# A change to a kernel

A Trainium2 kernel in raw Bass. Each change is traced through the code before it is run; then its result is given, and at the end why.

## The inputs

From the reference program:

~~~python
D_MODEL = 1024
BATCH = 1
SEQ = 128
DEPTH = 4
DEC_BATCH = 1
DEC_SEQ = 128
PAST_LEN = 128
GRID_W = 64
N_MIXERS = 3
N_DN = (DEPTH + 2) // 3
N_SC = (DEPTH + 1) // 3
N_NA = DEPTH // 3
N_DENSE = (DEPTH + 1) // 2
N_MOE = DEPTH // 2
DN_DK = 128
DN_DV = 128
DN_HEADS = D_MODEL // DN_DK
DN_CONV = 3
DN_CHUNK = 64
SC_CONV = 3
NA_HD = 64
NA_HEADS = D_MODEL // NA_HD
WIN_H = 8
WIN_W = 16
NA_QB = WIN_W
NA_KB = 2 * WIN_W
D_FF = 2816
N_EXPERTS = 8
TOP_K = 2
D_FF_EXPERT = 1408
EPS = 1e-6
NEG_INF = -1e30
kernel_name = "hybrid_diffusion_trunk_step"
~~~

The reference program's inputs, by name, type and shape:

~~~text
x_prompt: float32 [1, 128, 1024]
x_sample: float32 [1, 128, 1024]
state_dn: float32 [1, 2, 2, 8, 128, 128]
cache_na_k: float32 [1, 1, 16, 128, 64]
cache_na_v: float32 [1, 1, 16, 128, 64]
c: float32 [1, 1024]
c_ctx: float32 [1024]
ada_w: float32 [4, 1024, 6144]
ada_b: float32 [4, 6144]
norm_mix: float32 [4, 1024]
norm_ffn: float32 [4, 1024]
dn_w_in: float32 [2, 1024, 4096]
dn_w_ab: float32 [2, 1024, 32]
dn_conv: float32 [2, 3, 3072]
dn_a_log: float32 [2, 2, 8]
dn_dt_bias: float32 [2, 2, 8]
dn_norm: float32 [2, 128]
dn_w_out: float32 [2, 1024, 1024]
sc_w_in: float32 [1, 1024, 3072]
sc_conv: float32 [1, 3, 1024]
sc_w_out: float32 [1, 1024, 1024]
na_w_qkv: float32 [1, 1024, 3072]
na_q_norm: float32 [1, 64]
na_k_norm: float32 [1, 64]
na_rpb: float32 [1, 16, 15, 31]
na_w_out: float32 [1, 1024, 1024]
ff_w_gu: float32 [2, 1024, 5632]
ff_w_down: float32 [2, 2816, 1024]
moe_router: float32 [2, 1024, 8]
moe_w_gu: float32 [2, 8, 1024, 2816]
moe_w_down: float32 [2, 8, 1408, 1024]
~~~

## The kernel

This version passes the check below. Parts that the changes do not touch are left out, as marked.

~~~python
from contextlib import ExitStack
import numpy as np
import concourse.bass as bass
from concourse import mybir
ALU = mybir.AluOpType
ACT = mybir.ActivationFunctionType
AX = mybir.AxisListType
F32 = mybir.dt.float32
P = 128
DM = 1024
KC = DM // P
T = 128
NT = 2 * T
DEPTH = 4
H = 8
# ... lines 16 to 22 stand in the diff
SLOTS = 11
SLOT = 3072
SCR = 3
LEV = 6
KIND = ["dn", "sc", "na", "dn"]
C_ID, C_ONE, C_TF, C_TB, C_BLK, C_NAM, C_LEV = 0, 128, 256, 384, 512, 640, 768
C_RK = C_LEV + LEV * 2 * P
NCONST = C_RK + NE * NE
def shape_constants():
# ... lines 32 to 42 left out
    for l in range(LEV):
        b = 1 << l
        m = ((i // (2 * b)) == (j // (2 * b))) & ((i // b) % 2 == 1) & ((j // b) % 2 == 0)
        c[:, C_LEV + 2 * l * P:C_LEV + (2 * l + 1) * P] = m
# ... lines 47 to 56 stand in the diff
            for _ in range(n):
                while ptr in held:
                    ptr = (ptr + 1) % SLOTS
                landed[ptr] += 16 * dmas
                self.slot.append(ptr)
                self.before.append(holder[ptr])
                self.arrived.append(landed[ptr])
# ... lines 64 to 70 stand in the diff
                self.scratch[l] = s0
# ... lines 72 to 80 stand in the diff
                k += 1
# ... lines 82 to 91 left out
PLAN = Plan()
DN_LAYERS = [l for l in range(DEPTH) if KIND[l] == "dn"]
def trunk(nc, a, outs):
    y_p, y_s, new_dn, new_k, new_v = outs
    with ExitStack() as ctx:
        def sb(name, shape):
            return ctx.enter_context(nc.sbuf_tensor(name, shape, F32))
        def sem(name):
            return ctx.enter_context(nc.semaphore(name))
        ring = sb("ring", [P, SLOTS, SLOT])
# ... lines 102 to 113 stand in the diff
        arow = sb("arow", [P, 32])
        sm = sb("sm", [P, 24, 32])
        ps = ctx.enter_context(nc.psum_tensor("ps", [P, 8, 512], F32))
        rpad = nc.dram_tensor("rpb_rows", (NH * 3, GRID_W * 127), F32, kind="Internal").ap()
        ident = cst[:, C_ID:C_ID + P]
        ones = cst[:, C_ONE:C_ONE + P]
# ... lines 120 to 126 left out
        def wk(off, *dims):
            n = int(np.prod(dims))
            assert off + n <= 10240
            v = work[:, off:off + n]
            if len(dims) == 1:
                return v
            names = "abcd"[:len(dims)]
            return v.rearrange("p (%s) -> p %s" % (" ".join(names), " ".join(names)),
                               **dict(zip(names, dims)))
        def scratch(l, off, *dims):
            s0 = PLAN.scratch[l]
            v = ring[:, s0:s0 + SCR, :].rearrange("p s n -> p (s n)")[:, off:off + int(np.prod(dims))]
            assert off + int(np.prod(dims)) <= SCR * SLOT
            if len(dims) == 1:
                return v
            names = "abcd"[:len(dims)]
            return v.rearrange("p (%s) -> p %s" % (" ".join(names), " ".join(names)),
                               **dict(zip(names, dims)))
        mixT = wk(0, KC, NT)
        W1, W2, W3, W4 = 2048, 4096, 6144, 8192
        xtok = wk(0, 2, DM)
# ... lines 148 to 154 stand in the diff
        y_e = wk(5120, DM)
        G_sel, G_cmb = wk(6144, 2, P), wk(6400, 2, P)
# ... lines 157 to 165 left out
        qT, kT, zT = wk(W1, KC, NT), wk(W2, KC, NT), wk(W3, KC, NT)
        vtok = wk(W4, H, 2, P)
# ... lines 168 to 176 stand in the diff
        state_out = [sem("state_out0"), sem("state_out1")]
        kv_out, y_out = sem("kv_out"), sem("y_out")
        unit_done = sem("unit_done")
        p_pro, p_ss, p_gu, p_ab, p_at = (sem("p_" + n) for n in ("pro", "ss", "gu", "ab", "at"))
        d_ae, d_ar = sem("d_ae"), sem("d_ar")
        p_l2, p_vt, p_kt, p_ct, p_fin = (sem("p_" + n) for n in ("l2", "vt", "kt", "ct", "fin"))
# ... lines 183 to 190 stand in the diff
            sem("d_" + n) for n in ("dec", "qd", "m", "u", "r0", "y", "z", "v"))
        d_loc, d_max, d_p, d_pt = (sem("d_" + n) for n in ("loc", "max", "p", "pt"))
        a_chain, a_pro, a_sq, a_rs, a_h, a_pj, a_sl, a_silu, a_l2sq, a_l2n, a_l2r, a_gate = (
            sem("a_" + n) for n in ("chain", "pro", "sq", "rs", "h", "pj", "sl", "silu", "l2sq", "l2n", "l2r", "gate"))
        a_dec, a_qe, a_t, a_o = (sem("a_" + n) for n in ("dec", "qe", "t", "o"))
        a_cp, a_exp, a_pt, a_mix = (sem("a_" + n) for n in ("cp", "exp", "pt", "mix"))
        o_z = sem("o_z")
        moe_in = [sem(f"moe_in{x}") for x in range(SLOTS)]
        moe = {n: sem(f"m_{n}") for n in
             ("p_gu", "p_tr", "p_down", "p_sc", "p_st", "p_ga", "p_ht", "p_rt",
# ... lines 201 to 207 stand in the diff
        VT0, KT0 = {0: 0, 2: 4, 3: 8}, {0: 0, 2: 2, 3: 4}
        MIX0 = {0: 0, 1: 4, 3: 8}
# ... lines 210 to 220 stand in the diff
            n = int(np.prod(dims))
            v = sm[:, i, 0:n]
            if len(dims) == 1:
                return v
            names = "abcd"[:len(dims)]
            return v.rearrange("p (%s) -> p %s" % (" ".join(names), " ".join(names)),
                               **dict(zip(names, dims)))
        DTB, EXPA, U_, BCP, MAX0, AU, EX, LN1, EB, G_, B1, BETA, GC, TG, EG, KD, NEG_EG, BKD = range(18)
        LG, CMB, MX4, GQ, SEL, MX = range(18, 24)
# ... lines 230 to 234 left out
        def S0(l): return scratch(l, 5120, 2, H, P)
        def STG(l, p): return scratch(l, 7168 + 256 * p, 2, P)
# ... lines 237 to 242 stand in the diff
        def RS(l, b): return scratch(l, (8192 if KIND[l] == "na" else 3584) + 512 * b, 512)
        def SS(p): return scratch(2, 4096 + 768 * p, 2, 384)
# ... lines 245 to 251 left out
        def _(sp):
# ... lines 253 to 255 left out
            done = [0]
            def slot_free(n):
                if PLAN.before[n] is None:
                    return
                free(*PLAN.before[n])
            def free(kind, m):
# ... lines 262 to 268 left out
                else:
                    sp.wait_ge(d_mix, 4 if m == 0 else 12)
                    for out in state_out:
                        sp.wait_ge(out, 64 if m == 0 else 128)
            def panel(n, w, n0, width):
                slot_free(n)
# ... lines 275 to 280 stand in the diff
                sp.dma_start(g, gate).then_inc(landed, 16)
                sp.dma_start(v, up).then_inc(landed, 16)
# ... lines 283 to 298 stand in the diff
                    c = it * DFE + j * P
                    ffn_unit(PLAN.slot[n0 + j], slot_in[PLAN.slot[n0 + j]],
# ... lines 301 to 303 left out
                def expert(it, j):
                    gu, dn = a["moe_w_gu"][l // 2], a["moe_w_down"][l // 2]
# ... lines 306 to 336 left out
        def _(po):
            def rows(k, r0, src):
                po.dma_start(prow[r0:r0 + src.shape[0], k, 0:src.shape[1]], src).then_inc(par_in, 16)
# ... lines 340 to 347 left out
            for j in range(3):
                rows(5, 8 * j, a["sc_conv"][0, j].rearrange("(n p) -> n p", p=P))
# ... lines 350 to 357 stand in the diff
                    .then_inc(small_in, 16)
# ... lines 359 to 407 left out
        def _(pe):
            def mm(out, lhsT, rhs, start=True, stop=True, **kw):
                return pe.matmul(out, lhsT, rhs, start=start, stop=stop, **kw)
            def arrive(n):
                pe.wait_ge(slot_in[PLAN.slot[n]], PLAN.arrived[n])
            pe.wait_ge(consts_in, 16)
            pe.wait_ge(x_in, 32)
            for b in range(4):
                for k in range(2):
                    for g in range(2):
                        c = 2 * b + k
# ... lines 419 to 456 stand in the diff
                    ins = mm(ps[:, 7, 0:NT], ones, hT[:, k, :], k == 0, k == KC - 1)
                ins.then_inc(p_ss, 1)
            def project(n, b, rhs, s=None):
                arrive(n)
                w = ring[:, PLAN.slot[n], 0:KC * 256].rearrange("p (k n) -> p k n", k=KC)
                for c in range(2):
                    for k in range(KC):
                        if s is not None and c == 0:
                            pe.wait_ge(d_h, 8 * s + k + 1)
                            pe.wait_ge(a_h, 8 * s + k + 1)
                        ins = mm(ps[:, b, c * NT:(c + 1) * NT], w[:, k, c * P:(c + 1) * P], rhs[:, k, :],
# ... lines 468 to 477 stand in the diff
                    pe.wait_ge(a_l2n, L20[l] + w - 1)
                mm(ps[:, src_bank, :], mat, SQ(l, w % 2)).then_inc(p_l2, 1)
            def deltanet(l):
                i = DN_LAYERS.index(l)
                u = PLAN.first[l]["in"]
# ... lines 483 to 489 stand in the diff
                        mm(ps[:, 6, 32 * g:32 * g + 32], hT[:, k, g * P:(g + 1) * P], wab[:, k, :],
                           k == 0, k == KC - 1)
                mm(ps[:, 6, 64:96], ones[0:1, :], arow[0:1, :]).then_inc(p_ab, 1)
                pe.wait_ge(a_sl, SL0[l] + 12)
                for m in range(4):
                    if m >= 2:
                        pe.wait_ge(d_vt, VT0[l] + m - 1)
                    for c in range(4):
                        h, g = 2 * m + c // 2, c % 2
# ... lines 499 to 506 stand in the diff
                    for c in range(4):
                        ins = pe.transpose(ps[:, 4 + m, c * P:(c + 1) * P], kT[:, 4 * m + c, 0:P], ident)
# ... lines 509 to 537 left out
                    def f(h, p, hd, X, Y, Z):
                        if lev == 0:
                            pe.wait_ge(d_qd, hd + 1)
                            pe.wait_ge(a_qe, hd + 1)
                        else:
                            pe.wait_ge(d_u, nth(hd, lev - 1))
                        for c, d, g in combos():
                            ins = pe.transpose(cols(X, c), UU(l, p)[:, c, :], ident)
                        ins.then_inc(p_t, 1)
                    return f
                def s_m(lev):
                    def f(h, p, hd, X, Y, Z):
                        pe.wait_ge(a_t, nth(hd, lev - 1))
                        for c, d, g in combos():
                            ins = mm(cols(X, c), AT(l, p)[:, c, :], TT(l, p)[:, c, :])
                        ins.then_inc(p_m, 1)
                    return f
                def s_mu(lev):
                    def f(h, p, hd, X, Y, Z):
                        pe.wait_ge(d_m, nth(hd, lev - 1))
                        for c, d, g in combos():
                            ins = mm(cols(Y, c), MM(l, p)[:, c, :], UU(l, p)[:, c, :])
                        ins.then_inc(p_mu, 1)
# ... lines 561 to 590 left out
                steps = [s_kk, s_t(0)]
                for lev in range(1, LEV):
# ... lines 593 to 601 stand in the diff
            def shortconv(l):
                u = PLAN.first[l]["in"]
                for n in range(12):
                    j, part = n // 3, n % 3
                    if n >= 2:
                        m = n - 2
                        if m % 3 == 2:
# ... lines 609 to 622 stand in the diff
                        ins = pe.transpose(ps[:, 6 + m, c * P:(c + 1) * P],
                                           kctok[:, (4 * m + c) * P:(4 * m + c + 1) * P], ident)
                    ins.then_inc(p_ct, 1)
                pe.wait_ge(a_pj, PJ0[l] + 12)
                for m in range(4):
                    if m >= 2:
                        pe.wait_ge(d_vt, VT0[l] + m - 1)
                    for c in range(4):
                        ch, g = 4 * (m % 2) + c, m // 2
# ... lines 632 to 639 stand in the diff
                    for c in range(4):
                        ins = pe.transpose(ps[:, 4 + m, c * P:(c + 1) * P], kT[:, 4 * m + c, 0:P], ident)
# ... lines 642 to 647 stand in the diff
                        pe.wait_ge(d_loc, j - 1)
# ... lines 649 to 683 left out
            done = [0]
# ... lines 685 to 799 left out
            def ffn(l):
# ... lines 801 to 827 left out
                with pe.Fori(1, revs) as it:
                    gate_up(it, 0, False)
                    down(it - 1, SLOTS - 1)
                    for j in range(1, SLOTS):
                        gate_up(it, j, False)
# ... lines 833 to 840 stand in the diff
                (experts if l % 2 else ffn)(l)
            pe.wait_ge(d_x, 8 * DEPTH)
# ... lines 843 to 848 left out
        def _(act):
            chained = [0]
            def link(ins):
                chained[0] += 1
                ins.then_inc(a_chain, 1)
# ... lines 854 to 867 stand in the diff
                f(rstd[:], rstd[:], ACT.Exp, scale=-0.5).then_inc(a_rs, 1)
# ... lines 869 to 876 stand in the diff
                n = len(srcs)
                for w in range(0, n + 2, 2):
# ... lines 879 to 884 left out
                    if w >= 2:
# ... lines 886 to 892 left out
                        for v in both:
                            act.wait_ge(a_l2n, L20[l] + v + 1)
                            f(RS(l, v % 2), RS(l, v % 2), ACT.Exp, scale=-0.5).then_inc(a_l2r, 1)
            def deltanet(l):
                i = DN_LAYERS.index(l)
                u = PLAN.first[l]["in"]
                dest = [pair(t, w) for t in (qT, kT, mixT) for w in range(4)]
# ... lines 900 to 906 stand in the diff
                            f(CB(l, w % 2).rearrange("p c g n -> p (c g) n")[:, :, 1:129], ps4(w % 2),
                              ACT.Copy).then_inc(a_pj, 1)
                        else:
                            f(pair(zT, w - 12), ps[:, w % 2, :], ACT.Silu).then_inc(a_pj, 1)
# ... lines 911 to 944 left out
                steps = [s_qe, s_dec] + [s_t(x) for x in range(LEV - 1)] + [s_o]
# ... lines 946 to 949 left out
                groups(l, [pair(mixT, m) for m in range(4)], 8, 1.0 / P,
                       lambda w: act.wait_ge(a_o, H * (i + 1)) if w == 0 else None)
            def shortconv(l):
                u = PLAN.first[l]["in"]
                for j in range(4):
# ... lines 955 to 968 stand in the diff
                def soft(j):
# ... lines 970 to 976 left out
                def expo(j):
                    p = j % 2
                    act.wait_ge(d_max, j + 1)
                    for hh in range(2):
                        for m, (x, y) in enumerate(((0, 2 * P), (2 * P, 3 * P))):
                            ins = f(SS(p)[:, hh, x:y], SS(p)[:, hh, x:y], ACT.Exp,
                                    bias=sv(MX4, 32)[:, 8 * p + 2 * m + hh:8 * p + 2 * m + hh + 1],
# ... lines 984 to 997 left out
            done = [0]
# ... lines 999 to 1062 left out
        def _(dve):
            chained = [0]
            def link(ins):
                chained[0] += 1
                ins.then_inc(d_chain, 1)
# ... lines 1068 to 1125 stand in the diff
                for tap, first in ((1, True), (0, False), (2, False)):
# ... lines 1127 to 1135 left out
            def deltanet(l):
# ... lines 1137 to 1159 left out
                for m in range(4):
                    dve.wait_ge(p_vt, VT0[l] + m + 1)
                    cp(vtok[:, 2 * m:2 * m + 2].rearrange("p h g n -> p (h g n)"), ps[:, 4 + m % 2, :]).then_inc(d_vt, 1)
                for w in range(8):
# ... lines 1164 to 1169 stand in the diff
                for g in range(2):
                    stt(sv(G_, 2, 2, H)[:, :, g, :], sv(B1, 2, 2, H)[:, :, g, :], -1.0, expa, ALU.mult, ALU.mult)
                link(ts(sv(EB, 32), sv(EB, 32), 1.0, None, ALU.add))
                dve.reciprocal(sv(BETA, 32), sv(EB, 32)).then_inc(d_gate, 1)
# ... lines 1174 to 1182 left out
                def col(k, d, g, h):
# ... lines 1184 to 1217 left out
                    def f(h, p, hd, X, Y, Z):
                        dve.wait_ge(p_m, nth(hd, lev - 1))
                        halves(ps4(X), level(lev), MM(l, p), ALU.mult).then_inc(d_m, 1)
                    return f
                def s_u(lev):
                    def f(h, p, hd, X, Y, Z):
                        dve.wait_ge(p_mu, nth(hd, lev - 1))
                        tt(UU(l, p), UU(l, p), ps4(Y), ALU.subtract).then_inc(d_u, 1)
# ... lines 1226 to 1245 left out
                steps = [s_dec, s_qd]
# ... lines 1247 to 1256 stand in the diff
                    ins = stt(t, t, par[:, 4 + l, 72:73], RS(l, m % 2), ALU.mult, ALU.mult)
                    ins.then_inc(d_l2, 1)
                    dve.wait_ge(d_l2, L20[l] + 8 + m + 1)
                    tt(t, t, pair(zT, m), ALU.mult).then_inc(d_mix, 1)
            def shortconv(l):
# ... lines 1262 to 1265 left out
                link(ins)
# ... lines 1267 to 1273 stand in the diff
                    dve.wait_ge(d_prod, j + 1)
# ... lines 1275 to 1277 left out
                    tt(mixT[:, 2 * j:2 * j + 2, :], sc_y[:, b], sc_b[:, b], ALU.mult).then_inc(d_mix, 1)
# ... lines 1279 to 1284 stand in the diff
                for m in range(4):
                    dve.wait_ge(p_vt, VT0[l] + m + 1)
                    cp(na_vtok[:, m // 2, 512 * (m % 2):512 * (m % 2) + 512], ps[:, 4 + m % 2, :]).then_inc(d_vt, 1)
                link(ts(sv(GQ, 2)[:, 1:2], par[:, 6, 0:1], sv(GQ, 2)[:, 0:1], None, ALU.mult))
                for w in range(8):
                    t = pair(qT if w < 4 else kT, w % 4)
# ... lines 1291 to 1296 stand in the diff
                def local(j):
# ... lines 1298 to 1325 left out
            done = [0]
# ... lines 1327 to 1369 left out
            def experts(l):
# ... lines 1371 to 1429 left out
                for b in range(4):
# ... lines 1431 to 1437 stand in the diff
                c0, revs = FFN0[l], DFF // DFE
# ... lines 1439 to 1446 left out
                with dve.Fori(1, revs) as it:
                    for j in range(SLOTS):
# ... lines 1449 to 1457 stand in the diff
                norm(2 * l + 1)
# ... lines 1459 to 1480 left out
~~~

## The check

Each version is built for the chip and then run in the instruction-level simulator with its race detector on. The run must end, and the outputs must be finite and agree with the reference within bounds. A version can fail by a data race, a semaphore race, a deadlock, NaN or inf, wrong values, a read of memory that it has not written, or a refusal by the build. The simulator fills memory that was never written with NaN and refuses most reads of bytes that still belong to an earlier tile.

## Change 1, to the kernel above

~~~diff
--- before.py
+++ after.py
@@ -16,7 +16,7 @@
 NH = 16
 HD = 64
 DFF, DFE, NE, TOP_K = 2816, 1408, 8, 2
-N_PAR = 12 + 8 + 3 + 4 + 2
+N_PAR = 12 + 8 + 3 + 4
 GRID_W, WIN_H, WIN_W = 64, 8, 16
 EPS = 1e-6
 NEG = -1e30
@@ -47,10 +47,29 @@
         c[:, C_LEV + (2 * l + 1) * P:C_LEV + (2 * l + 2) * P] = m.T
     c[:, C_RK:] = (np.arange(NE)[:, None] > np.arange(NE)[None, :]).reshape(-1)
     return c
+N_IN = {"dn": 16, "sc": 12, "na": 12}
+ADA_K, ADA_T = KC, 3
+ADA_N = ADA_K * ADA_T
+EARLY, GATES, CORE, NA_IN, NA_GATES = 8, 16, 48, 8, 16
+def sequence(l):
+    ada = [("ada", x) for x in range(ADA_N * DEPTH)]
+    units = [("in", i) for i in range(N_IN[KIND[l]])]
+    if l == 0:
+        units = ada[:EARLY] + units + ada[EARLY:EARLY + GATES + CORE]
+    if KIND[l] == "na":
+        late = ada[EARLY + GATES + CORE:]
+        mixed = []
+        for i, u in enumerate(units):
+            mixed.append(u)
+            if 1 <= i <= NA_IN:
+                mixed.append(late[i - 1])
+        units = mixed + late[NA_IN:]
+    return units + [("out", i) for i in range(4)]
 class Plan:
     def __init__(self):
         self.first, self.slot, self.before, self.arrived = [], [], [], []
         self.scratch, self.scratch_before, self.moe_slot, self.moe_before = {}, {}, {}, {}
+        self.ada = {}
         holder, landed, ptr, held, k = [None] * SLOTS, [0] * SLOTS, 0, [], 0
         def add(n, dmas):
             nonlocal ptr
@@ -64,7 +83,7 @@
                 holder[ptr] = ("unit", len(self.slot) - 1)
                 ptr = (ptr + 1) % SLOTS
         for l in range(DEPTH):
-            f = {}
+            f = {"in": {}, "out": {}}
             if KIND[l] != "sc":
                 s0 = ptr if ptr + SCR <= SLOTS else 0
                 held = list(range(s0, s0 + SCR))
@@ -72,9 +91,9 @@
                 kinds = [holder[x] for x in held if holder[x]]
                 self.scratch_before[l] = ("moe" if any(k == "moe" for k, _ in kinds) else
                                           max([m for _, m in kinds], default=None))
-            for name, n, d in (("ada", 16, 1), ("in", {"dn": 16, "sc": 12, "na": 12}[KIND[l]], 1), ("out", 4, 1)):
-                f[name] = len(self.slot)
-                add(n, d)
+            for name, i in sequence(l):
+                (self.ada if name == "ada" else f[name])[i] = len(self.slot)
+                add(1, 1)
             if KIND[l] != "sc":
                 for s in held:
                     holder[s] = ("scratch", k)
@@ -102,12 +121,11 @@
         xT = sb("xT", [P, KC, NT])
         hT = sb("hT", [P, KC, NT])
         cst = sb("cst", [P, NCONST])
-        par = sb("par", [P, 9, P])
-        mod = sb("mod", [P, 6 * KC, 2])
-        gsc = sb("gsc", [P, 2, KC, 2])
+        par = sb("par", [P, 8, P])
+        mods = sb("mods", [P, DEPTH, 6 * KC, 2])
+        gscs = sb("gscs", [P, DEPTH, 2, KC, 2])
         csil = sb("csil", [P, 2, KC])
         eps = sb("eps", [P, 1])
-        rstd = sb("rstd", [P, NT])
         work = sb("work", [P, 10240])
         wab = sb("wab", [P, KC, 32])
         rout = sb("rout", [P, KC, NE])
@@ -148,7 +166,7 @@
         prow = wk(2048, 9, P)
         gate_s = wk(W1, 3, NT)
         act_s = wk(W1 + 768, 3, NT)
-        ada_rows = wk(W2, 2, 384)
+        rstd = wk(W4, NT)
         h_tok = wk(0, 2, DM)
         xg = wk(2048, KC, P)
         y_sum = wk(3072, KC, NT)
@@ -168,9 +186,9 @@
         ktok = hT[:, 0:4, :].rearrange("p a b -> p (a b)").rearrange("p (h n) -> p h n", h=H)
         na_bias = wk(W3, NH, P)
         na_vtok = wk(W4, 2, DM)
-        rpb_sb = wk(W4, 127)
+        rpb_sb = wk(W4 + 512, 127)
         slot_in = [sem(f"slot_in{i}") for i in range(SLOTS)]
-        consts_in, x_in, par_in = sem("consts_in"), sem("x_in"), sem("par_in")
+        consts_in, x_in, par_in, c_in = sem("consts_in"), sem("x_in"), sem("par_in"), sem("c_in")
         small_in = sem("small_in")
         s0_in, ctx_in, rpb_in, rpb_rows, bias_in = (sem("s0_in"), sem("ctx_in"), sem("rpb_in"),
                                                     sem("rpb_rows"), sem("bias_in"))
@@ -183,8 +201,8 @@
         p_kk, p_m, p_mu, p_t, p_y, p_z, p_tz, p_o = (
             sem("p_" + n) for n in ("kk", "m", "mu", "t", "y", "z", "tz", "o"))
         p_s, p_pt, p_av = sem("p_s"), sem("p_pt"), sem("p_av")
-        d_chain, d_pro, d_mod, d_x, d_h, d_prod, d_act, d_mix, d_conv, d_l2, d_vt, d_kt, d_ct = (
-            sem("d_" + n) for n in ("chain", "pro", "mod", "x", "h", "prod", "act", "mix", "conv", "l2",
+        d_chain, d_pro, d_x, d_h, d_prod, d_act, d_mix, d_conv, d_l2, d_vt, d_kt, d_ct = (
+            sem("d_" + n) for n in ("chain", "pro", "x", "h", "prod", "act", "mix", "conv", "l2",
                                     "vt", "kt", "ct"))
         d_gate, d_fin = sem("d_gate"), sem("d_fin")
         d_dec, d_qd, d_m, d_u, d_r0, d_y, d_z, d_v = (
@@ -201,7 +219,7 @@
               "a_silu", "a_at", "a_y", "a_s", "a_xg", "a_ht", "a_lg",
               "d_act", "d_y", "d_sc", "d_gc", "d_g", "d_xg", "d_ht", "d_sel", "d_np", "d_lg")}
         ctx.enter_context(nc.allow_non_contiguous_dma("weight panels and small parameters"))
-        IN_UNITS = {"dn": 16, "sc": 12, "na": 12}
+        PE_STEPS, AT_STEP = 19, [0, 1, 3, 4, 6, 7, 9, 10, 12, 13, 15, 16, 17, 18, 18]
         PJ0 = {0: 0, 1: 16, 2: 24, 3: 36}
         SL0 = {0: 0, 3: 12}
         L20 = {0: 0, 2: 12, 3: 20}
@@ -210,11 +228,14 @@
         SMALL = {0: 48, 1: 64, 3: 112}
         FFN0 = {0: 0, 2: 22}
         FB = [0, 1, 7]
-        ROWS = [64, 64, 64, 64, 73, 24, 2, 73, 16]
+        ROWS = [64, 64, 64, 64, 73, 24, 2, 73]
         def last_in(j):
             return 3 if j >= 3 else {0: 2, 1: 2, 2: 5}[j]
         def nth(hd, k):
             return 2 * (LEV - 1) * (hd // 2) + 2 * k + hd % 2 + 1
+        def spread(pairs, x, n):
+            at = n * pairs + x
+            return (at + 1) * CORE // (n * H // 2) > at * CORE // (n * H // 2)
         def ps4(b):
             return ps[:, b, :].rearrange("p (c n) -> p c n", c=4)
         def sv(i, *dims):
@@ -237,6 +258,10 @@
         def QE(l, p): return scratch(l, 7680 + 256 * p, 2, P)
         def R0(l, p): return scratch(l, 8192 + 256 * p, 2, P)
         def VS(l, p): return scratch(l, 8704 + 256 * p, 2, P)
+        def ROWS512(l, core=False):
+            if KIND[l] == "na":
+                return scratch(l, 4096, 512)
+            return hT[:, 4:6, :].rearrange("p k n -> p (k n)") if core else scratch(l, 4608, 512)
         def CB(l, b): return scratch(l, 520 * b, 2, 2, 130)
         def CY(l, b): return scratch(l, 1040 + 512 * b, 2, NT)
         def SQ(l, b): return scratch(l, (7168 if KIND[l] == "na" else 2560) + 512 * b, 512)
@@ -275,6 +300,12 @@
                 dst = ring[:, PLAN.slot[n], 0:KC * width].rearrange("p (k n) -> p k n", k=KC)
                 sp.dma_start(dst, w[:, n0:n0 + width].rearrange("(k p) n -> p k n", p=P)) \
                     .then_inc(slot_in[PLAN.slot[n]], 16)
+            def rows(i):
+                n, l, t, k = PLAN.ada[i], i // ADA_N, i // ADA_K % ADA_T, i % ADA_K
+                slot_free(n)
+                sp.dma_start(ring[:, PLAN.slot[n], 0:2048],
+                             a["ada_w"][l, k * P:(k + 1) * P, 2048 * t:2048 * (t + 1)]) \
+                    .then_inc(slot_in[PLAN.slot[n]], 16)
             def ffn_unit(s, landed, gate, up, down):
                 g = ring[:, s, 0:KC * P].rearrange("p (k n) -> p k n", k=KC)
                 v = ring[:, s, KC * P:2 * KC * P].rearrange("p (k n) -> p k n", k=KC)
@@ -283,16 +314,17 @@
                 sp.dma_start(ring[:, s, 2 * KC * P:SLOT], down).then_inc(landed, 16)
             for l in range(DEPTH):
                 f = PLAN.first[l]
-                for i in range(16):
-                    panel(f["ada"] + i, a["ada_w"][l], 384 * i, 384)
                 w_in, w_out = {"dn": (a["dn_w_in"][l // 3], a["dn_w_out"][l // 3]),
                                "sc": (a["sc_w_in"][0], a["sc_w_out"][0]),
                                "na": (a["na_w_qkv"][0], a["na_w_out"][0])}[KIND[l]]
-                for i in range(IN_UNITS[KIND[l]]):
-                    c = 4 * (i % 3) + i // 3 if KIND[l] == "sc" else i
-                    panel(f["in"] + i, w_in, 256 * c, 256)
-                for i in range(4):
-                    panel(f["out"] + i, w_out, 256 * i, 256)
+                for name, i in sequence(l):
+                    if name == "ada":
+                        rows(i)
+                    elif name == "in":
+                        c = 4 * (i % 3) + i // 3 if KIND[l] == "sc" else i
+                        panel(f["in"][i], w_in, 256 * c, 256)
+                    else:
+                        panel(f["out"][i], w_out, 256 * i, 256)
                 n0 = f["ffn"]
                 def dense(it, j):
                     gu, dn = a["ff_w_gu"][l // 2], a["ff_w_down"][l // 2]
@@ -350,8 +382,6 @@
             for half in range(2):
                 for r, nm in enumerate(("na_q_norm", "na_k_norm")):
                     po.dma_start(prow[r:r + 1, 6, half * HD:(half + 1) * HD], a[nm]).then_inc(par_in, 16)
-            rows(8, 0, a["c_ctx"].rearrange("(n p) -> n p", p=P))
-            rows(8, 8, a["c"][0].rearrange("(n p) -> n p", p=P))
             def dn_small(j):
                 po.dma_start(wab[:], a["dn_w_ab"][j].rearrange("(k p) n -> p k n", p=P)).then_inc(small_in, 16)
                 po.dma_start(arow[0:1, 0:16], a["dn_a_log"][j:j + 1].rearrange("o d h -> o (d h)")) \
@@ -419,38 +449,28 @@
                         ins = pe.transpose(ps[:, 2 + b, (2 * k + g) * P:(2 * k + g + 1) * P],
                                            xtok[:, g, c * P:(c + 1) * P], ident)
                 ins.then_inc(p_pro, 1)
-            pe.wait_ge(par_in, 16 * N_PAR)
-            for k, r in enumerate(ROWS):
-                ins = pe.transpose(ps[:, [0, 1, 6][k // 4], (k % 4) * P:(k % 4) * P + r],
-                                   prow[0:r, k, :], ident[0:r, 0:r])
-            ins.then_inc(p_pro, 1)
-            pe.wait_ge(a_pro, 1)
-            def ada(l):
-                f = PLAN.first[l]["ada"]
-                pe.wait_ge(d_mod, l)
-                for i in range(17):
-                    if i < 16:
-                        arrive(f + i)
-                        if i >= 2:
-                            pe.wait_ge(d_ae, 16 * l + i - 1)
-                        w = ring[:, PLAN.slot[f + i], :].rearrange("p (k n) -> p k n", k=KC)
-                        for m in range(2):
-                            for j in range(4):
-                                k = 2 * j + m
-                                ins = mm(ps[32 * j:32 * j + 2, i % 2, 0:384], csil[:, :, k], w[:, k, :],
-                                         m == 0, m == 1)
-                        ins.then_inc(unit_done, 1)
-                    if i >= 1:
-                        t = i - 1
-                        pe.wait_ge(d_ae, 16 * l + t + 1)
-                        if t >= 2:
-                            pe.wait_ge(d_ar, 16 * l + t - 1)
-                        for c in range(3):
-                            ins = pe.transpose(ps[:, 6 + t % 2, c * P:(c + 1) * P],
-                                               ada_rows[:, t % 2, c * P:(c + 1) * P], ident)
-                        ins.then_inc(p_at, 1)
+            pe.wait_ge(c_in, 32)
+            pe.transpose(ps[:, 1, 0:16], prow[0:16, 8, :], ident[0:16, 0:16]).then_inc(p_pro, 1)
+            ada_next, ada_turned = [0], [0]
+            def ada_turn(tr, buf):
+                t = ada_turned[0]
+                ada_turned[0] += 1
+                pe.wait_ge(d_ae, t + 1)
+                for c in range(4):
+                    ins = pe.transpose(ps[:, tr, c * P:(c + 1) * P], buf[:, c * P:(c + 1) * P], ident)
+                ins.then_inc(p_at, 1)
+            def ada(acc, tr, buf):
+                i = ada_next[0]
+                ada_next[0] += 1
+                n, k = PLAN.ada[i], i % ADA_K
+                if k == 0 and ada_turned[0] < i // ADA_K:
+                    ada_turn(tr, buf)
+                arrive(n)
+                for q in range(4):
+                    ins = mm(ps[32 * q:32 * q + 2, acc, :], csil[:, :, k],
+                             ring[:, PLAN.slot[n], 512 * q:512 * q + 512], k == 0, k == ADA_K - 1)
+                ins.then_inc(unit_done, 1)
             def norm(s):
-                pe.wait_ge(d_ar, 16 * (s // 2 + 1))
                 for k in range(KC):
                     if k % 4 == 0:
                         pe.wait_ge(a_sq, 2 * s + k // 4 + 1)
@@ -468,10 +488,11 @@
                                  k == 0, k == KC - 1)
                 ins.then_inc(unit_done, 1)
             def out_proj(l):
+                pe.wait_ge(d_ar, ada_turned[0])
                 for i in range(4):
                     if i >= 2:
                         pe.wait_ge(d_x, 8 * l + i - 1)
-                    project(PLAN.first[l]["out"] + i, i % 2, mixT)
+                    project(PLAN.first[l]["out"][i], i % 2, mixT)
             def sums(l, w, src_bank, mat):
                 pe.wait_ge(a_l2sq, L20[l] + w + 1)
                 if w >= 2:
@@ -483,7 +504,7 @@
                 for w in range(16):
                     if w >= 2:
                         pe.wait_ge(a_pj, PJ0[l] + w - 1)
-                    project(u + w, w % 2, hT, 2 * l if w == 0 else None)
+                    project(u[w], w % 2, hT, 2 * l if w == 0 else None)
                 pe.wait_ge(small_in, SMALL[l])
                 for g in range(2):
                     for k in range(KC):
@@ -499,8 +520,14 @@
                         ins = pe.transpose(ps[:, 4 + m % 2, c * P:(c + 1) * P],
                                            mixT[:, h, g * P:(g + 1) * P], ident)
                     ins.then_inc(p_vt, 1)
+                pe.wait_ge(a_pj, PJ0[l] + 16)
                 for w in range(8):
                     sums(l, w, 2 + w % 2, ones)
+                    if l == 0:
+                        for _ in range(GATES // 8):
+                            ada(0, 1, ROWS512(l))
+                if l == 0:
+                    ada_turn(1, ROWS512(l))
                 pe.wait_ge(d_vt, VT0[l] + 4)
                 pe.wait_ge(d_l2, L20[l] + 8)
                 for m in range(2):
@@ -593,9 +620,13 @@
                     steps += [s_m(lev), s_mu(lev)] + ([s_t(lev)] if lev < LEV - 1 else [])
                 steps += [s_y, s_z, s_tz, s_o]
                 for h0 in range(0, H, 2):
-                    for step in steps:
+                    for x, step in enumerate(steps):
                         for p in range(2):
                             step(h0 + p, p, H * i + h0 + p, 2 + 2 * p, 3 + 2 * p, 6 + p)
+                        if l == 0 and spread(h0 // 2, x, len(steps)):
+                            ada(0, 1, ROWS512(l, True))
+                if l == 0:
+                    ada_turn(1, ROWS512(l, True))
                 for m in range(4):
                     sums(l, 8 + m, 2 + m % 2, ones)
                 pe.wait_ge(d_mix, MIX0[l] + 4)
@@ -609,14 +640,17 @@
                             pe.wait_ge(d_prod, m // 3 + 1)
                         else:
                             pe.wait_ge(a_pj, PJ0[l] + 2 * (m // 3) + m % 3 + 1)
-                    project(u + n, n % 2, hT, 2 * l if n == 0 else None)
+                    project(u[n], n % 2, hT, 2 * l if n == 0 else None)
                 pe.wait_ge(d_mix, MIX0[l] + 4)
             def attention(l):
                 u = PLAN.first[l]["in"]
                 for w in range(12):
                     if w >= 2:
                         pe.wait_ge(a_pj, PJ0[l] + w - 1)
-                    project(u + w, w % 2, hT, 2 * l if w == 0 else None)
+                    project(u[w], w % 2, hT, 2 * l if w == 0 else None)
+                    if 1 <= w <= NA_IN:
+                        ada(2, 3, ROWS512(l))
+                ada_turn(3, ROWS512(l))
                 pe.wait_ge(ctx_in, 32)
                 for m in range(2):
                     for c in range(4):
@@ -632,8 +666,12 @@
                         ins = pe.transpose(ps[:, 4 + m % 2, c * P:(c + 1) * P],
                                            mixT[:, ch, g * P:(g + 1) * P], ident)
                     ins.then_inc(p_vt, 1)
+                pe.wait_ge(d_ar, ada_turned[0])
                 for w in range(8):
                     sums(l, w, 2 + w % 2, blk64)
+                    for _ in range(NA_GATES // 8):
+                        ada(0, 1, ROWS512(l))
+                ada_turn(1, ROWS512(l))
                 pe.wait_ge(d_vt, VT0[l] + 4)
                 pe.wait_ge(d_l2, L20[l] + 8)
                 for m in range(2):
@@ -642,6 +680,7 @@
                     ins.then_inc(p_kt, 1)
                 pe.wait_ge(d_ct, 2)
                 pe.wait_ge(d_kt, KT0[l] + 2)
+                pe.wait_ge(d_ar, ada_turned[0])
                 def scores(j):
                     p = j % 2
                     if j >= 2:
@@ -833,8 +872,17 @@
                         down(it, j - 1)
                 down(revs - 1, SLOTS - 1, stop=True)
             for l in range(DEPTH):
-                ada(l)
                 norm(2 * l)
+                if l == 0:
+                    pe.wait_ge(a_pro, 1)
+                    for _ in range(EARLY):
+                        ada(0, 1, ROWS512(0))
+                    pe.wait_ge(par_in, 16 * N_PAR)
+                    for k, r in enumerate(ROWS):
+                        ins = pe.transpose(ps[:, 4 + k // 4, (k % 4) * P:(k % 4) * P + r],
+                                           prow[0:r, k, :], ident[0:r, 0:r])
+                    ins.then_inc(p_pro, 1)
+                    ada_turn(1, ROWS512(0))
                 {"dn": deltanet, "sc": shortconv, "na": attention}[KIND[l]](l)
                 out_proj(l)
                 norm(2 * l + 1)
@@ -854,14 +902,16 @@
                 act.wait_ge(a_chain, chained[0])
             def f(out, in_, fn, **kw):
                 return act.activation(out, in_, fn, **kw)
-            act.wait_ge(d_pro, 6)
-            f(csil[:].rearrange("p g k -> p (g k)"), par[:, 8, 0:16], ACT.Silu).then_inc(a_pro, 1)
+            act.dma_start(prow[0:8, 8, :], a["c_ctx"].rearrange("(n p) -> n p", p=P)).then_inc(c_in, 16)
+            act.dma_start(prow[8:16, 8, :], a["c"][0].rearrange("(n p) -> n p", p=P)).then_inc(c_in, 16)
+            act.wait_ge(d_pro, 5)
+            f(csil[:].rearrange("p g k -> p (g k)"), sv(LG, 16), ACT.Silu).then_inc(a_pro, 1)
             def norm(s):
                 for half in range(2):
                     if s > 0:
                         act.wait_ge(d_x, 4 * s - 2 + 2 * half)
                     else:
-                        act.wait_ge(d_pro, 6)
+                        act.wait_ge(d_pro, 4)
                     f(hT[:, 4 * half:4 * half + 4, :], xT[:, 4 * half:4 * half + 4, :], ACT.Square).then_inc(a_sq, 1)
                 act.wait_ge(p_ss, s + 1)
                 link(f(rstd[:], ps[:, 7, 0:NT], ACT.Ln, scale=1.0 / DM, bias=eps[:, 0:1]))
@@ -869,8 +919,8 @@
                 l, m = s // 2, s % 2
                 for k in range(KC):
                     act.wait_ge(d_h, 8 * s + k + 1)
-                    f(hT[:, k, P:NT], mixT[:, k, P:NT], ACT.Identity, scale=gsc[:, m, k, 1:2],
-                      bias=mod[:, 24 * m + k, 1:2]).then_inc(a_h, 1)
+                    f(hT[:, k, P:NT], mixT[:, k, P:NT], ACT.Identity, scale=gscs[:, l, m, k, 1:2],
+                      bias=mods[:, l, 24 * m + k, 1:2]).then_inc(a_h, 1)
             def group(l, w, src, scale):
                 f(SQ(l, w % 2), src, ACT.Square).then_inc(a_l2sq, 1)
             def groups(l, srcs, w0, scale, ready):
@@ -900,7 +950,7 @@
                 act.wait_ge(d_conv, 13 * i + 1)
                 for w in range(17):
                     if w < 16:
-                        act.wait_ge(unit_done, u + w + 1)
+                        act.wait_ge(unit_done, u[w] + 1)
                         if w < 12:
                             if w >= 2:
                                 act.wait_ge(d_conv, 13 * i + w)
@@ -955,14 +1005,14 @@
                     if j >= 2:
                         act.wait_ge(d_mix, MIX0[l] + j - 1)
                     for part, t in ((0, sc_b), (1, sc_c)):
-                        act.wait_ge(unit_done, u + 3 * j + part + 1)
+                        act.wait_ge(unit_done, u[3 * j + part] + 1)
                         f(t[:, j % 2].rearrange("p c n -> p (c n)"), ps[:, (3 * j + part) % 2, :],
                           ACT.Copy).then_inc(a_pj, 1)
             def attention(l):
                 u = PLAN.first[l]["in"]
                 dest = [pair(t, w) for t in (qT, kT, mixT) for w in range(4)]
                 for w in range(12):
-                    act.wait_ge(unit_done, u + w + 1)
+                    act.wait_ge(unit_done, u[w] + 1)
                     f(dest[w], ps[:, w % 2, :], ACT.Copy).then_inc(a_pj, 1)
                 groups(l, [pair(qT, w) for w in range(4)] + [pair(kT, w) for w in range(4)], 0, 1.0 / HD,
                        lambda w: act.wait_ge(a_pj, PJ0[l] + 12) if w == 0 else None)
@@ -1068,58 +1118,57 @@
                 dve.wait_ge(d_chain, chained[0])
             tt, ts, stt, cp = dve.tensor_tensor, dve.tensor_scalar, dve.scalar_tensor_tensor, dve.tensor_copy
             dve.memset(eps[:], EPS)
+            dve.memset(ps[:, 0, :], 0.0)
             for b in range(4):
                 dve.wait_ge(p_pro, b + 1)
                 cp(pair(xT, b), ps[:, 2 + b, :]).then_inc(d_pro, 1)
             dve.wait_ge(p_pro, 5)
-            dve.wait_ge(consts_in, 16)
-            for k, r in enumerate(ROWS):
-                ins = cp(par[:, k, 0:r], ps[:, [0, 1, 6][k // 4], (k % 4) * P:(k % 4) * P + r])
-            link(ins)
-            link(dve.memset(ps[:, 0:2, 0:384], 0.0))
-            ts(sv(GQ, 2)[:, 0:1], ones[:, 0:1], float(HD) ** -0.5, None, ALU.mult).then_inc(d_pro, 2)
-            def modulation(l):
-                dve.wait_ge(d_x, 8 * l)
-                for i in range(17):
-                    if i < 16:
-                        dve.wait_ge(unit_done, PLAN.first[l]["ada"] + i + 1)
-                        if i >= 2:
-                            dve.wait_ge(p_at, 16 * l + i - 1)
-                        cp(ada_rows[:, i % 2, :], ps[:, i % 2, 0:384]).then_inc(d_ae, 1)
-                    if i >= 1:
-                        t = i - 1
-                        dve.wait_ge(p_at, 16 * l + t + 1)
-                        part = ps[:, 6 + t % 2, 0:384].rearrange("p (c j m) -> p c m j", c=3, j=4)
-                        dve.tensor_reduce(mod[:, 3 * t:3 * t + 3, :], part[:, :, 0:2, :], AX.X, ALU.add) \
-                            .then_inc(d_ar, 1)
-                dve.wait_ge(d_ar, 16 * (l + 1))
-                if l == 0:
-                    dve.wait_ge(d_pro, 6)
-                link(tt(mod[:], mod[:],
-                        par[:, l, 0:48, None].to_broadcast([P, 48, 2]), ALU.add))
-                for m in range(2):
-                    ins = stt(gsc[:, m], mod[:, 24 * m + 8:24 * m + 16, :], 1.0,
-                              par[:, l, 48 + 8 * m:56 + 8 * m, None].to_broadcast([P, KC, 2]), ALU.add, ALU.mult)
-                ins.then_inc(d_mod, 1)
-                dve.wait_ge(d_mod, l + 1)
+            cp(sv(LG, 16), ps[:, 1, 0:16]).then_inc(d_pro, 1)
+            def parameters():
+                dve.wait_ge(p_pro, 6)
+                dve.wait_ge(consts_in, 16)
+                for k, r in enumerate(ROWS):
+                    ins = cp(par[:, k, 0:r], ps[:, 4 + k // 4, (k % 4) * P:(k % 4) * P + r])
+                link(ins)
+                link(ts(sv(GQ, 2)[:, 0:1], ones[:, 0:1], float(HD) ** -0.5, None, ALU.mult))
+            ada_out, ada_in = [0], [0]
+            def ada_rows(acc, buf):
+                t = ada_out[0]
+                ada_out[0] += 1
+                dve.wait_ge(unit_done, PLAN.ada[ADA_K * (t + 1) - 1] + 1)
+                cp(buf, ps[:, acc, :]).then_inc(d_ae, 1)
+            def modulation(tr):
+                i = ada_in[0]
+                ada_in[0] += 1
+                l, t = i // ADA_T, i % ADA_T
+                dve.wait_ge(p_at, i + 1)
+                new = mods[:, l, 16 * t:16 * t + 16, :].rearrange("p (q s) g -> p s q g", q=4)
+                bias = par[:, l, 16 * t:16 * t + 16].rearrange("p (q s) -> p s q", q=4)[:, :, :, None]
+                got = ps[:, tr, :].rearrange("p (s q r) -> p s q r", s=4, q=4)[:, :, :, 0:2]
+                tt(new, got, bias.to_broadcast([P, 4, 4, 2]), ALU.add).then_inc(d_ar, 1)
+                if t != 1:
+                    m = t // 2
+                    dve.wait_ge(d_ar, i + 1)
+                    link(stt(gscs[:, l, m], mods[:, l, 24 * m + 8:24 * m + 16, :], 1.0,
+                             par[:, l, 48 + 8 * m:56 + 8 * m, None].to_broadcast([P, KC, 2]), ALU.add, ALU.mult))
             def norm(s):
                 m = s % 2
                 dve.wait_ge(a_rs, s + 1)
                 for k in range(KC):
                     link(tt(mixT[:, k, :], xT[:, k, :], rstd[:], ALU.mult))
-                    ts(hT[:, k, 0:P], mixT[:, k, 0:P], gsc[:, m, k, 0:1], mod[:, 24 * m + k, 0:1],
+                    ts(hT[:, k, 0:P], mixT[:, k, 0:P], gscs[:, s // 2, m, k, 0:1], mods[:, s // 2, 24 * m + k, 0:1],
                        ALU.mult, ALU.add).then_inc(d_h, 1)
-            def residual(b, bank, col):
+            def residual(l, b, bank, col):
                 for c in range(2):
                     for g in range(2):
                         k = 2 * b + c
                         ins = stt(xT[:, k, g * P:(g + 1) * P], ps[:, bank, c * NT + g * P:c * NT + (g + 1) * P],
-                                  mod[:, col + k, g:g + 1], xT[:, k, g * P:(g + 1) * P], ALU.mult, ALU.add)
+                                  mods[:, l, col + k, g:g + 1], xT[:, k, g * P:(g + 1) * P], ALU.mult, ALU.add)
                 ins.then_inc(d_x, 1)
             def out_proj(l):
                 for i in range(4):
-                    dve.wait_ge(unit_done, PLAN.first[l]["out"] + i + 1)
-                    residual(i, i % 2, 16)
+                    dve.wait_ge(unit_done, PLAN.first[l]["out"][i] + 1)
+                    residual(l, i, i % 2, 16)
             def conv(ys, xs, ws):
                 def v(t):
                     return t.rearrange("p (g n) -> p g n", g=2)
@@ -1164,6 +1213,13 @@
                     t = pair(qT if w < 4 else kT, w % 4)
                     dve.wait_ge(a_l2r, L20[l] + w + 1)
                     stt(t, t, float(P) ** -0.5 if w < 4 else 1.0, RS(l, w % 2), ALU.mult, ALU.mult).then_inc(d_l2, 1)
+                    if l == 0:
+                        if w == 4:
+                            modulation(1)
+                        if w in (3, 7):
+                            ada_rows(0, ROWS512(l))
+                if l == 0:
+                    modulation(1)
                 dve.wait_ge(a_gate, 2 * i + 1)
                 link(tt(sv(B1, 32), sv(MAX0, 32), sv(LN1, 32), ALU.add))
                 expa = sv(EXPA, 16).rearrange("p (d h) -> p d h", d=2)
@@ -1247,10 +1303,21 @@
                 for lev in range(1, LEV):
                     steps += [s_m(lev), s_u(lev)]
                 steps += [s_y, s_z, s_v]
+                done = 0
                 for h0 in range(0, H, 2):
-                    for step in steps:
+                    for x, step in enumerate(steps):
                         for p in range(2):
                             step(h0 + p, p, H * i + h0 + p, 2 + 2 * p, 3 + 2 * p, 6 + p)
+                        if l == 0:
+                            now = sum(spread(y // PE_STEPS, y % PE_STEPS, PE_STEPS)
+                                      for y in range(PE_STEPS * (h0 // 2) + AT_STEP[x] + 1))
+                            if ada_in[0] < ada_out[0] and now > done:
+                                modulation(1)
+                            if now // ADA_K > done // ADA_K:
+                                ada_rows(0, ROWS512(l, True))
+                            done = now
+                if l == 0:
+                    modulation(1)
                 for m in range(4):
                     dve.wait_ge(a_l2r, L20[l] + 8 + m + 1)
                     t = pair(mixT, m)
@@ -1267,7 +1334,7 @@
                 for j in range(4):
                     b = j % 2
                     dve.wait_ge(a_pj, PJ0[l] + 2 * j + 2)
-                    dve.wait_ge(unit_done, u + 3 * j + 3)
+                    dve.wait_ge(unit_done, u[3 * j + 2] + 1)
                     tt(sc_cu[:, b].rearrange("p c g n -> p (c g) n")[:, :, 1:129],
                        sc_c[:, b].rearrange("p c (g n) -> p (c g) n", g=2), ps4((3 * j + 2) % 2),
                        ALU.mult).then_inc(d_prod, 1)
@@ -1279,6 +1346,8 @@
             def attention(l):
                 dve.wait_ge(bias_in, 64)
                 link(tt(na_bias, na_bias, cst[:, None, C_NAM:C_NAM + P].to_broadcast([P, NH, P]), ALU.add))
+                ada_rows(2, ROWS512(l))
+                modulation(3)
                 for m in range(2):
                     dve.wait_ge(p_ct, m + 1)
                     cp(kctxT[:, 4 * m:4 * m + 4, :].rearrange("p c n -> p (c n)"), ps[:, 6 + m, :]).then_inc(d_ct, 1)
@@ -1291,6 +1360,11 @@
                     dve.wait_ge(a_l2r, L20[l] + w + 1)
                     stt(t, t, sv(GQ, 2)[:, 1:2] if w < 4 else par[:, 6, 1:2], RS(l, w % 2),
                         ALU.mult, ALU.mult).then_inc(d_l2, 1)
+                    if w == 4:
+                        modulation(1)
+                    if w in (3, 7):
+                        ada_rows(0, ROWS512(l))
+                modulation(1)
                 for m in range(2):
                     dve.wait_ge(p_kt, KT0[l] + m + 1)
                     cp(ktok_na[:, 512 * m:512 * m + 512], ps[:, 4 + m, :]).then_inc(d_kt, 1)
@@ -1431,7 +1505,7 @@
                     for k in (2 * b, 2 * b + 1):
                         for g in range(2):
                             t = slice(g * P, (g + 1) * P)
-                            ins = stt(xT[:, k, t], y_sum[:, k, t], mod[:, 40 + k, g:g + 1], xT[:, k, t],
+                            ins = stt(xT[:, k, t], y_sum[:, k, t], mods[:, l, 40 + k, g:g + 1], xT[:, k, t],
                                       ALU.mult, ALU.add)
                     ins.then_inc(d_x, 1)
             def ffn(l):
@@ -1449,9 +1523,12 @@
                         unit(it, j, False)
                 dve.wait_ge(unit_done, PLAN.first[l]["ffn"] + SLOTS * revs)
                 for b in range(4):
-                    residual(b, 2 + b, 40)
+                    residual(l, b, 2 + b, 40)
             for l in range(DEPTH):
-                modulation(l)
+                if l == 0:
+                    parameters()
+                    ada_rows(0, ROWS512(0))
+                    modulation(1)
                 norm(2 * l)
                 {"dn": deltanet, "sc": shortconv, "na": attention}[KIND[l]](l)
                 out_proj(l)
~~~

### Trace

1. Hunks in order.
- N_PAR drops by 2. `sequence(l)` replaces the fixed unit order. The plan stores `f["in"]` and `f["out"]` as dicts plus `self.ada`.
- `par` shrinks to 8 rows. `mods` and `gscs` become per layer. `rstd` moves to work offset 8192, and `rpb_sb` moves to 8704.
- `c_in` is new and `d_mod` goes. `PE_STEPS` and `AT_STEP` are new, as are `spread` and `ROWS512`.
- SP loads `rows(i)`. Pool drops the two c rows, and ACT issues them on `c_in`.
- PE: `ada(acc, tr, buf)` uses banks 0/1 in layer 0 and 2/3 then 0/1 in layer 2, with turns signalled by `p_at`. It is interleaved into the sums, the core steps and the projections.
- ACT: csil is read from `sv(LG,16)`. Scale and bias come from `gscs`/`mods`.
- DVE: memset of bank 0, `parameters`, `ada_rows` and `modulation` are interleaved. `residual` takes l.

2. Do plan order and PE order agree, given that `unit_done` counts plan indices? There are 96 ada units. Layer 0 plans ada 0..7, in 0..15, ada 8..71 and out 0..3. PE issues 8 early, 16 projections, 2 per `sums` over 8 trips (8..23), then the core units, then out. Layer 2 interleaves one after each of w=1..8, then issues 16 in the sums, which matches `1 <= i <= NA_IN` and `late[NA_IN:]`. The orders agree if the core issues 48.

3. Prologue. DVE memsets bank 0 and copies banks 2..5 and then bank 1, so `d_pro` reaches 5. ACT waits 5 and increments `a_pro`; PE waits `a_pro` before the first ada into bank 0, so the zeros precede it. `p_pro` 5 is the c transpose and 6 the parameter transposes in banks 4 and 5, whose x copies are finished by then. The bank 0 memset also covers the partitions the four 2-row outputs never write, so `cp(buf, ps[:, acc, :])` reads only written bytes. `prow` (2048..3199) underlies `qT`, but ACT's write of qT follows `unit_done` of the first projection, which follows the transposes on PE. Good.

4. Does norm(0) order with modulation? PE `ada_turn` waits `d_ae` 1; DVE `ada_rows` waits `unit_done` 8, then `modulation` waits `p_at` 1. DVE norm comes after, and its `d_h` gates the first projection. Bank 1 is read by modulation before projection 1 writes it. The shapes match: new is [P,4,4,2], from q of 4 with s of 4, and got takes s, q and the first 2 of 32.

5. Gates in layer 0. Bank 0 is free after `pe.wait_ge(a_pj, PJ0[l] + 16)`. Units 8..15 follow sums 0..3. DVE calls `ada_rows` after w=3, needing unit 15, which PE issues after sums 3. At i=16 PE has turned 1 < 2 and calls `ada_turn`, waiting `d_ae` 2. `modulation` at w=4 waits `p_at` 2, and PE reaches that after sums 4. `ada_rows` at w=7 needs unit 23, after sums 7. The final turn gives turned=3. No cycle is met here.

6. Space of `ROWS512(0)`: 4608..5119 lies after RS (3584..4607) and before S0 (5120). Other scratch users in lines 230 to 234 and 245 to 251 are left out. The core version is hT[:,4:6], clear of ktok in hT[:,0:4].

7. Core: how many PE steps are there? `steps = [s_kk, s_t(0)]` gives 2. For lev 1..5, `[s_m, s_mu]` plus `s_t` when `lev < LEV - 1`, with LEV = 6: lev 1..4 give 3 each = 12, lev 5 gives 2. Then `[s_y, s_z, s_tz, s_o]` gives 4. The total is 20. The PE call is `spread(h0 // 2, x, len(steps))` with n = 20. DVE counts with `PE_STEPS` = 19. Does the difference matter?
PE indices: 0 kk, 1 t0, 2 m1, 3 mu1, 4 t1, 5 m2, 6 mu2, 7 t2, 8 m3, 9 mu3, 10 t3, 11 m4, 12 mu4, 13 t4, 14 m5, 15 mu5, 16 y, 17 z, 18 tz, 19 o.

8. PE schedule: the core units issued after step `at` are floor((at+1)*48/80). After at=12: floor(7.8) = 7. After at=13: floor(8.4) = 8. So core unit 8, ada index 31, is issued after step 13, s_t(4), for both p.

9. DVE schedule in pair 0: `now` = floor((AT_STEP[x]+1)*48/76). The DVE steps are dec, qd, m1, u1, m2, u2, m3, u3, m4, u4, ... x=7 (u3), AT 10: floor(6.95) = 6. x=8 (m4), AT 12: floor(13*48/76) = floor(8.21) = 8. So after m4, `now // 8` = 1 > 6 // 8 = 0, and `ada_rows(0, ROWS512(l, True))` is emitted before u4. No modulation precedes it, since ada_in = ada_out = 3.

10. What does that `ada_rows` wait for? t = 3, so it waits for `unit_done >= PLAN.ada[31] + 1`, the unit PE issues after s_t(4). And s_t(4) waits `d_u, nth(hd, 3)`, which is 7 for hd=0. `d_u` rises once per s_u per p: u1 gives 2, u2 gives 4, u3 gives 6. The 7th comes from u4, which sits behind `ada_rows` on DVE. PE waits for DVE's u4, and DVE waits for PE's unit 31. Could another increment open it? `unit_done` comes only from PE in the printed code, and `d_u` only from s_u. The engines' streams are in order, so nothing passes the waits.

11. Was it safe with equal counts? With n=20 on DVE, AT 12 would give 7 and AT 13 would give 8, after u4, so the wait would be met. The mismatch of 19 against 20 is therefore the cause, not rounding harmless on both sides.

12. Remaining places. `rstd` at 8192 shares bytes with na_vtok, which a DMA may still be writing out when norm(5) starts; the issue and wait lines of `kv_out` are left out, so nothing is concluded. `rpb_sb` at 8704 clears rstd (8192..8447). In layer 2, the turn in banks 2/3 is followed by `pe.wait_ge(d_ar, ada_turned[0])` before the sums reuse them. `out_proj` likewise waits `d_ar` before reusing bank 1.

13. Weighing: the cycle in steps 8 to 10 lies in layer 0, head pair 0, on every schedule, before any layer 2 hazard. Nothing in the earlier prologue or gates shows a race. The forecast is that PE stops at s_t(4) and DVE stops at the fourth row copy, and the run hangs.

Verdict before the run: it deadlocks (chance of passing: 4 in 100).

### Result

The version deadlocked.

~~~text
DeadlockException: Deadlock detected!
simulate(): machine quiescent with 61 timeline(s) still parked — deadlock:
  core 0 I-1202: parked on SemWait { wait: SyncWait { sync_type: semaphore, id: 190, ant_name: Some("a_o"), wait_mode: sem_ge_imm, wait_value: Some(1), wait_reg: None }, receive_overhead_ns: 8 }
  core 0 I-158: parked on SemWait { wait: SyncWait { sync_type: semaphore, id: 125, ant_name: Some("unit_done"), wait_mode: sem_ge_imm, wait_value: Some(48), wait_reg: None }, receive_overhead_ns: 0 }
  core 0 I-1991: parked on SemWait { wait: SyncWait { sync_type: semaphore, id: 166, ant_name: Some("d_u"), wait_mode: sem_ge_imm, wait_value: Some(7), wait_reg: None }, receive_overhead_ns: 29 }
  core 0 I-8107: parked on SemWait { wait: SyncWait { sync_type: semaphore, id: 141, ant_name: Some("p_t"), wa
~~~

## Trying a fix

Steps 7 to 11 found it. The value 48 of `unit_done` equals `PLAN.ada[31] + 1`, and `d_u` 7 is PE's `s_t(4)` on I-1991; the message is cut after `p_t`. `PE_STEPS` must be 20, and the last `AT_STEP` entry 19, or the 48th core unit is never counted.

~~~diff
--- before.py
+++ after.py
@@ -220,5 +220,5 @@
               "d_act", "d_y", "d_sc", "d_gc", "d_g", "d_xg", "d_ht", "d_sel", "d_np", "d_lg")}
         ctx.enter_context(nc.allow_non_contiguous_dma("weight panels and small parameters"))
-        PE_STEPS, AT_STEP = 19, [0, 1, 3, 4, 6, 7, 9, 10, 12, 13, 15, 16, 17, 18, 18]
+        PE_STEPS, AT_STEP = 20, [0, 1, 3, 4, 6, 7, 9, 10, 12, 13, 15, 16, 17, 18, 19]
         PJ0 = {0: 0, 1: 16, 2: 24, 3: 36}
         SL0 = {0: 0, 3: 12}
~~~

With 20 steps the row copies follow u4, m2 and v in alternate pairs, each after the DVE step that lets PE issue the eighth unit. The last entry gives 80 * 48 / 80 = 48, so six copies and six turns match. Entry 19 likely relies on `s_o` needing only `s_v`. The main risk is a hidden race: `rstd` at 8192 against the output of `na_vtok`, whose waits are left out. Chance of passing: 77 in 100.

The patched version failed with a data race.

~~~text
RaceCondition: Single-core race (core 0)
WRITE(work) without proper synchronization with prior op READ(work) that updates kv_out to 16, but this WRITE only waited on kv_out >= 0. The prior op is SDMA packets on SWDGE queue 0 (qPoolDynamic) engines 0,1,2,3,4,5,6,7,8,9,10,11,12,13,14,15 (#64 on engine 0).
Prior Instruction I-1227 :  PL DMACopy wait:S[d_vt]>=6 out=[dt.float32@out_4_set:[[64, 128], [8192, 16], [1, 64]]] in=[dt.float32@work_set+8192:[[10240, 128], [64, 16], [1, 64]]] queue=qPoolDynamic mode=Copy oob_is_err=True cce_op=AluOpType.bypass single_packet=False ant_dge_precooked=False  update:S[kv_out]+=16
Current Instruction I-8834 : ACT Activation wait:S[p_ss]>=6 out=[dt.float32@work_set+8192:[[10240, 128], [1, 256]]] in=[dt.float32@ps_set+3584:[[4096, 128], [1, 256]], dt.float32@eps_set:[[1, 128], [1, 1]], 0.0009765625, 0] func=ActivationFunctionType.Ln  update:S[a_chain]++1
~~~

### A second try, on top of the first

The deadlock is gone, and a race that it hid now shows. I-8834 is ACT's `Ln` in `norm(5)`, which waits for `p_ss` 6 and writes `rstd` at work 8192 to 8447. I-1227 is Pool's copy of new V. Its source is 16 steps of 64 elements from work 8192, so columns 8192 to 9215, the first half of `na_vtok`. ACT has waited on `kv_out` for nothing, so the DMA may still be reading. Change 1 set it off with `rstd = wk(W4, NT)`. The repair needs bytes that no output DMA reads. The second half of `na_vtok`, from 9216, is read only on chip in the printed code, before `d_x` lets `norm(5)` start. A wait would rest on a `kv_out` total that is left out.

~~~diff
--- before.py
+++ after.py
@@ -167,5 +167,5 @@
         gate_s = wk(W1, 3, NT)
         act_s = wk(W1 + 768, 3, NT)
-        rstd = wk(W4, NT)
+        rstd = wk(W4 + DM, NT)
         h_tok = wk(0, 2, DM)
         xg = wk(2048, KC, P)
~~~

The new bytes are 9216 to 9471, below 10240, outside the V source and clear of `rpb_sb` at 8704 to 8830. The V copy waits for only two of layer 2's four `d_vt` steps, so it likely never reads the second half. `vtok` covers both places alike. The remaining risk is a left-out tile or DMA that uses 9216 upward, which seems unlikely, or a further hidden race. Chance of passing: 82 in 100.

The patched version passed the check.

The run confirms both edits together: the 20-step schedule ends, and `rstd` at 9216 raises no race; it was not run on a chip. The patch cures both faults. It adds no wait and keeps the per-layer modulation, the interleaved core units and the shared work space. The free place at 9216 rested on left-out users of `work`, and no run tested the move alone. A wait for the full `kv_out` increment before `norm(5)` writes `rstd` would be another mend, but the total to wait for is not printed.

## Why change 1 failed

The deciding rule for the hang comes from the code: each engine's waits block its later instructions, and each awaited increment lies behind the other wait. Before the change nothing of this kind could arise in the core, because the ada units ran before the layer's norm and no row copy stood among DVE's core steps. A chip would hang too, since its engines synchronize only through semaphores.

The second fault has its own rule. A DMA still reads its source after it has been issued, and the ordering that a kernel has is its completion semaphore, as the Trainium skill's page on DMA says. An engine may overwrite those bytes when its write is ordered after the full increment, for example by its own wait or by a chain of waits through another engine. The race message shows that no such order leads to the `Ln` of `norm(5)`: its waits cover `kv_out` only to 0, and the copy raises it to 16. Before the change `rstd` was a tensor of its own, so no output DMA could be reading its bytes.

The trace in hindsight. Steps 7 to 10 decided the first result, and they hold. Step 11 tests only the fourth row copy: with 20 alone and the old last entry of 18, the loop would end at floor(79·48/80) = 47 and leave the sixth core copy unissued, which the entry 19 supplies.

Step 12 named the pair behind the second fault, `rstd` against the output from `na_vtok`, and left it open because the wait lines are left out. The first run stopped in layer 0 and could not settle it; the second run did, as a race. The patched version passed, so the scratch users that step 6 could not see do no harm in the simulated run.

To carry over. When one engine's instruction stream is placed by a formula that predicts another engine's progress, count the real step list against the constant. Then check at each crossing that the awaited unit does not depend on a later step of the waiting engine, and that the final total is still reached. When a tensor moves into shared space, look also for DMAs that may still be reading or writing those bytes.
